# A change to a kernel

A Trainium2 kernel in Tile for eight cores. Each change is traced through the code before it is run; then its result is given, and at the end why.

## The inputs

From the reference program:

~~~python
D_MODEL = 1024
BATCH = 1
SEQ = 256
DEPTH = 1
N_MIXERS = 4
NORM_EPS = 1e-6
NEG_INF = -1e30
F32 = jnp.float32
MOBA_HEADS = 16
MOBA_HEAD_DIM = D_MODEL // MOBA_HEADS
MOBA_BLOCK = 256
MOBA_TOPK = 3
MOBA_Q_CHUNK = 16
RWKV_HEAD_DIM = 64
RWKV_HEADS = D_MODEL // RWKV_HEAD_DIM
RWKV_DECAY_LORA = 64
RWKV_AAA_LORA = 64
RWKV_GATE_LORA = 160
RWKV_GN_EPS = 64e-5
RWKV_N_MIX = 6
SSD_D_INNER = 2 * D_MODEL
SSD_HEAD_DIM = 64
SSD_HEADS = SSD_D_INNER // SSD_HEAD_DIM
SSD_GROUPS = 4
SSD_STATE = 128
SSD_CONV = 4
SSD_CHUNK = 128
SSD_CONV_DIM = SSD_D_INNER + 2 * SSD_GROUPS * SSD_STATE
SSD_IN_DIM = SSD_D_INNER + SSD_CONV_DIM + SSD_HEADS
SSD_NORM_EPS = 1e-5
CONF_KERNEL = 31
CONF_LN_EPS = 1e-5
D_FF = 2816
FFN_CONV = 3
kernel_name = 'hybrid_moba_rwkv7_ssd_conformer'
~~~

The reference program's inputs, by name, type and shape, before any split over the cores:

~~~text
x: bfloat16 [1, 256, 1024]
norm_mix: bfloat16 [1, 1024]
norm_ffn: bfloat16 [1, 1024]
norm_final: bfloat16 [1024]
ffn_w_up: bfloat16 [1, 1024, 5632]
ffn_conv_w: bfloat16 [1, 3, 5632]
ffn_conv_b: bfloat16 [1, 5632]
ffn_w_down: bfloat16 [1, 2816, 1024]
moba_w_qkv: bfloat16 [1, 1024, 3072]
moba_w_o: bfloat16 [1, 1024, 1024]
rwkv_mu: bfloat16 [0, 6, 1024]
rwkv_w_rkv: bfloat16 [0, 3, 1024, 1024]
rwkv_w0: bfloat16 [0, 1024]
rwkv_w1: bfloat16 [0, 1024, 64]
rwkv_w2: bfloat16 [0, 64, 1024]
rwkv_a0: bfloat16 [0, 1024]
rwkv_a1: bfloat16 [0, 1024, 64]
rwkv_a2: bfloat16 [0, 64, 1024]
rwkv_g1: bfloat16 [0, 1024, 160]
rwkv_g2: bfloat16 [0, 160, 1024]
rwkv_k_k: bfloat16 [0, 1024]
rwkv_k_a: bfloat16 [0, 1024]
rwkv_r_k: bfloat16 [0, 16, 64]
rwkv_gn_w: bfloat16 [0, 1024]
rwkv_gn_b: bfloat16 [0, 1024]
rwkv_w_o: bfloat16 [0, 1024, 1024]
ssd_w_in: bfloat16 [0, 1024, 5152]
ssd_conv_w: bfloat16 [0, 4, 3072]
ssd_conv_b: bfloat16 [0, 3072]
ssd_dt_bias: bfloat16 [0, 32]
ssd_a_log: bfloat16 [0, 32]
ssd_d: bfloat16 [0, 32]
ssd_norm_w: bfloat16 [0, 2048]
ssd_w_out: bfloat16 [0, 2048, 1024]
conf_w_pw1: bfloat16 [0, 1024, 2048]
conf_b_pw1: bfloat16 [0, 2048]
conf_dw_w: bfloat16 [0, 31, 1024]
conf_dw_b: bfloat16 [0, 1024]
conf_ln_w: bfloat16 [0, 1024]
conf_ln_b: bfloat16 [0, 1024]
conf_w_pw2: bfloat16 [0, 1024, 1024]
conf_b_pw2: bfloat16 [0, 1024]
~~~

## The kernel

This version passes the check below.

~~~python
import concourse.bass as bass
from concourse import mybir
from concourse.masks import make_identity
RG = [list(range(8))]
BF = mybir.dt.bfloat16
F16 = mybir.dt.float16
F32 = mybir.dt.float32
ALU = mybir.AluOpType
AF = mybir.ActivationFunctionType
AX = mybir.AxisListType
ET = mybir.EngineType
FT = [(0, 128), (128, 128), (256, 96)]
FS = 352
DFF = 2816
EPS = 1e-6
SEPS = 1024 * EPS
def input_shard_spec():
    c8 = ("core_a", "core_b", "hbm")
    return {
        "moba_w_o": (None, None, c8),
        "ffn_w_down": (None, None, c8),
    }
def kernel(tc, ins, outs):
    nc = tc.nc
    out = outs[0][0]
    x = ins["x"][0]
    wqkv = ins["moba_w_qkv"][0]
    wo = ins["moba_w_o"][0]
    wup = ins["ffn_w_up"][0]
    wdn = ins["ffn_w_down"][0]
    cw = ins["ffn_conv_w"][0].rearrange("j (g f) -> (j g) f", g=2)
    cb = ins["ffn_conv_b"][0].rearrange("(g f) -> g f", g=2)
    with tc.sbuf_pool(name="sb", bufs=1) as sb, tc.psum_pool(name="ps", bufs=1) as ps:
        oall = [sb.tile([128, 8, 128], BF, name=f"oall{b}") for b in range(2)]
        xall = [sb.tile([128, 8, 128], BF, name=f"xall{b}") for b in range(2)]
        sall = [sb.tile([128, 8, 1], F32, name=f"sall{b}") for b in range(2)]
        hall = [[sb.tile([128, 8, 128], BF, name=f"hall{b}{t}") for t in range(3)] for b in range(2)]
        tall = [sb.tile([128, 8, 1], F32, name=f"tall{b}") for b in range(2)]
        yall = [sb.tile([128, 8, 128], BF, name=f"yall{b}") for b in range(2)]
        shared = [t[:] for t in (*oall, *xall, *sall, *tall, *yall)]
        shared += [hall[b][t][0:fn] for b in range(2) for t, (f0, fn) in enumerate(FT)]
        with tc.manual_schedule(engines={ET.PE, ET.Activation, ET.DVE, ET.Pool, ET.SP}), \
                tc.collective(replica_groups=RG, shared_outs=shared, sems=24) as cc:
            sems = list(cc.sems)
            def gather(dst, src):
                r = sems.pop()
                inc = cc.remote_dma_broadcast_einops(dst, src, remote_sem=r, repeat="R p f -> S p R f")
                cc.wait_inc(r, inc, acquire=[dst])
            x_sb = [sb.tile([128, 1024], BF, name=f"x_sb{b}") for b in range(2)]
            nc.sync.dma_start(out=x_sb[0][:], in_=x[0:128, :])
            nc.scalar.dma_start(out=x_sb[1][:], in_=x[128:256, :])
            rows = sb.tile([8, 128], BF, name="rows")
            nc.scalar.dma_start(out=rows[:], in_=ins["norm_mix"][0].rearrange("(k p) -> k p", p=128))
            pid = nc.sync.partition_id()
            w_sb = [sb.tile([128, 8, 128], BF, name=f"w{i}_sb") for i in range(3)]
            def load_w(i):
                nc.sync.dma_start(
                    out=w_sb[i][:],
                    in_=wqkv[:, bass.ds(pid * 128 + i * 1024, 128)].rearrange("(k p) e -> p k e", p=128))
            load_w(1)
            for h in range(2):
                nc.sync.dma_start(
                    out=w_sb[0][:, 4 * h:4 * h + 4, :],
                    in_=wqkv[512 * h:512 * h + 512, bass.ds(pid * 128, 128)].rearrange("(k p) e -> p k e", p=128))
            crow = sb.tile([8, FS], BF, name="crow")
            nc.sync.dma_start(out=crow[0:6, :], in_=cw[:, bass.ds(pid * FS, FS)])
            nc.sync.dma_start(out=crow[6:8, :], in_=cb[:, bass.ds(pid * FS, FS)])
            load_w(2)
            wo_sb = sb.tile([128, 8, 128], BF, name="wo_sb")
            nc.sync.dma_start(out=wo_sb[:], in_=wo.rearrange("(k p) c -> p k c", p=128))
            row2 = sb.tile([1, 2, 128], BF, name="row2")
            nc.sync.dma_start(out=row2[:, 0, :], in_=ins["norm_ffn"][0:1, bass.ds(pid * 128, 128)])
            nc.sync.dma_start(out=row2[:, 1, :], in_=ins["norm_final"][bass.ds(pid * 128, 128)].unsqueeze(0))
            wup_sb = sb.tile([128, 8, 2, FS], BF, name="wup_sb")
            def load_up(h, g):
                nc.sync.dma_start(
                    out=wup_sb[:, 2 * h:2 * h + 2, g, :],
                    in_=wup[256 * h:256 * h + 256, bass.ds(pid * FS + g * DFF, FS)].rearrange("(k p) e -> p k e", p=128))
            for q in range(4):
                load_up(q, 0)
            load_up(0, 1)
            def gated_up(q):
                nc.gpsimd.memset(wup_sb[0:1, 2 * q:2 * q + 1, 1, 0:2], 0.0)
                load_up(q, 1)
            wdn_sb = [sb.tile([128, 8, 128], BF, name=f"wdn_sb{t}") for t in range(3)]
            wdr = wdn.rearrange("(r f) c -> f r c", r=8)
            def load_dn(pieces):
                for t, h in pieces:
                    f0, fn = FT[t]
                    nc.gpsimd.memset(wdn_sb[t][0:1, 4 * h:4 * h + 4, 0:2], 0.0)
                    nc.sync.dma_start(out=wdn_sb[t][0:fn, 4 * h:4 * h + 4], in_=wdr[f0:f0 + fn, 4 * h:4 * h + 4])
            dum = sb.tile([128, 128], BF, name="dum")
            nc.vector.memset(dum[:], 0.0)
            tiny = sb.tile([1, 8], F32, name="tiny")
            nc.vector.memset(tiny[:], 0.0)
            identb = sb.tile([128, 128], BF, name="identb")
            make_identity(nc, identb[:])
            half = sb.tile([128, 2], F32, name="half")
            nc.gpsimd.memset(half[:], -0.5)
            epst = sb.tile([128, 1], F32, name="epst")
            nc.gpsimd.memset(epst[:], SEPS)
            mask = sb.tile([128, 2, 128], BF, name="mask")
            nc.gpsimd.memset(mask[:], 0.0)
            nc.gpsimd.affine_select(
                out=mask[:, 1, :], in_=mask[:, 1, :], compare_op=ALU.is_ge, fill=-1e30,
                base=0, pattern=[[-1, 128]], channel_multiplier=1)
            nc.scalar.activation(out=tiny[:, 1:2], in_=tiny[:, 0:1], func=AF.Exp)
            onesb = sb.tile([128, 1], BF, name="onesb")
            nc.vector.memset(onesb[:], 1.0)
            ones16 = sb.tile([128, 128], F16, name="ones16")
            nc.vector.memset(ones16[:], 1.0)
            u_sb = sb.tile([128, 3, 2, 258], BF, name="u_sb")
            nc.vector.memset(u_sb[:, :, :, 0:2], 0.0)
            ident16 = sb.tile([128, 128], F16, name="ident16")
            nc.vector.tensor_copy(ident16[:], identb[:])
            onesr = sb.tile([1, 128], BF, name="onesr")
            nc.vector.memset(onesr[:], 1.0)
            def warm(n, tag, name):
                d = ps.tile([128, 128], F32, name=name, tag=tag)
                for _ in range(n):
                    nc.tensor.matmul(d[:], lhsT=dum[:], rhs=dum[:], start=True, stop=True)
            pid_t = nc.tensor.partition_id()
            warm(14, "p7", "wm0")
            tps = [ps.tile([128, 2, 2, 128], BF, name=f"tp{kk}", tag=f"p{kk}") for kk in range(4)]
            gp = ps.tile([128, 8], BF, name="gp", tag="p4")
            for b in range(2):
                for k in range(8):
                    nc.tensor.transpose(tps[k // 2][:, k % 2, b, :], x_sb[b][:, k * 128:(k + 1) * 128], identb[:])
                if b == 0:
                    nc.tensor.transpose(gp[:], rows[:], identb[0:8, 0:8])
            gT = sb.tile([128, 8], F32, name="gT")
            junk = sb.tile([128, 2, 512], BF, name="junk")
            ss = sb.tile([128, 2, 2], F32, name="ss")
            ms = sb.tile([128, 2], F32, name="ms")
            rs = sb.tile([128, 2], F32, name="rs")
            dg = sb.tile([128, 2, 128], F16, name="dg")
            for b in range(2):
                nc.scalar.activation(out=junk[:, 0, :], in_=x_sb[b][:, 0:512], func=AF.Square, scale=2.0 ** -9,
                                     accum_out=ss[:, b, 0:1])
                nc.vector.scalar_tensor_tensor(
                    out=junk[:, 1, :], in0=x_sb[b][:, 512:1024], scalar=2.0 ** -18, in1=x_sb[b][:, 512:1024],
                    op0=ALU.mult, op1=ALU.mult, accum_out=ss[:, b, 1:2])
            nc.vector.tensor_scalar(out=gT[:], in0=gp[:], scalar1=1.0 / 16, scalar2=None, op0=ALU.mult)
            for b in range(2):
                nc.vector.tensor_scalar(out=ms[:, b:b + 1], in0=ss[:, b, 0:1], scalar1=ss[:, b, 1:2], scalar2=SEPS * 2.0 ** -18,
                                        op0=ALU.add, op1=ALU.add)
            nc.gpsimd.tensor_tensor(out=rs[:], in0=ms[:], in1=half[:], op=ALU.pow)
            hT = sb.tile([128, 8, 256], F16, name="hT")
            def hev(k):
                src = tps[k // 2][:, k % 2].rearrange("p b s -> p (b s)")
                if k // 2 % 2 == 0:
                    nc.scalar.activation(out=hT[:, k, :], in_=src, func=AF.Copy, scale=gT[:, k:k + 1])
                else:
                    nc.vector.tensor_scalar(out=hT[:, k, :], in0=src, scalar1=gT[:, k:k + 1], scalar2=None, op0=ALU.mult)
            for k in (0, 1, 2, 3, 4, 5, 6):
                hev(k)
            for b in range(2):
                nc.vector.tensor_scalar(out=dg[:, b, :], in0=ident16[:], scalar1=rs[:, b:b + 1], scalar2=None, op0=ALU.mult)
            hev(7)
            kp = ps.tile([128, 256], F32, name="kp", tag="p5")[:]
            qp = ps.tile([128, 256], F32, name="qp", tag="p6")[:]
            rbp = ps.tile([128, 2, 128], F32, name="rbp", tag="p4")
            rb = sb.tile([128, 256], F32, name="rb")
            qT = sb.tile([128, 256], F16, name="qT")
            kT = sb.tile([128, 256], F16, name="kT")
            v_sb = sb.tile([128, 2, 128], BF, name="v_sb")
            sps = [[ps.tile([128, 128 + 128 * b], F32, name=f"sp{b}{h}", tag=f"p{2 * b + h}") for h in range(2)] for b in range(2)]
            def kmm(k):
                nc.tensor.matmul(kp, lhsT=w_sb[1][:, k, :], rhs=hT[:, k, :], start=k == 0, stop=k == 7)
            def qmm(k):
                nc.tensor.matmul(qp, lhsT=w_sb[0][:, k, :], rhs=hT[:, k, :], start=k == 0, stop=k == 7)
            def smask(b):
                for h in range(2):
                    nc.tensor.matmul(sps[b][h][:], lhsT=identb[:], rhs=mask[:, 1 - b:2, :].rearrange("p j k -> p (j k)"),
                                     start=True, stop=False)
            def score(b):
                for h in range(2):
                    hs = slice(64 * h, 64 * h + 64)
                    nc.tensor.matmul(sps[b][h][:], lhsT=qT[hs, 128 * b:128 * b + 128], rhs=kT[hs, 0:128 + 128 * b],
                                     start=False, stop=True)
            vp = [ps.tile([128, 128], F32, name=f"vp{b}", tag=["p7", "p4"][b]) for b in range(2)]
            def vmm(b):
                for k in range(8):
                    nc.tensor.matmul(vp[b][:], lhsT=hT[:, k, b * 128:(b + 1) * 128], rhs=w_sb[2][:, k, :],
                                     start=k == 0, stop=k == 7)
            for k in (0, 2, 3, 1, 6):
                kmm(k)
            qmm(0)
            qmm(2)
            kmm(4)
            qmm(3)
            qmm(1)
            kmm(5)
            nc.tensor.matmul(rbp[:].rearrange("p b s -> p (b s)"), lhsT=ones16[:],
                             rhs=dg[:].rearrange("p b s -> p (b s)"), start=True, stop=True)
            kmm(7)
            cp = ps.tile([128, 4, 8], BF, name="cp", tag="p7")
            for t, (f0, fn) in enumerate(FT):
                nc.tensor.transpose(cp[0:fn, t, :], crow[:, f0:f0 + fn], identb[0:8, 0:8])
            for k in range(4, 8):
                qmm(k)
            smask(0)
            smask(1)
            nc.scalar.copy(rb[:], rbp[:].rearrange("p b s -> p (b s)"))
            cTb = sb.tile([128, 3, 8], BF, name="cTb")
            nc.scalar.copy(cTb[:, 0:2, :], cp[:, 0:2, :])
            nc.scalar.copy(cTb[0:96, 2, :], cp[0:96, 2, :])
            cT = sb.tile([128, 3, 8], F32, name="cT")
            nc.scalar.copy(cT[:, 0:2, :], cTb[:, 0:2, :])
            nc.scalar.copy(cT[0:96, 2, :], cTb[0:96, 2, :])
            for b in range(2):
                bs = slice(128 * b, 128 * b + 128)
                nc.vector.tensor_tensor(out=kT[:, bs], in0=kp[:, bs], in1=rb[:, bs], op=ALU.mult)
                nc.vector.scalar_tensor_tensor(out=qT[:, bs], in0=qp[:, bs], scalar=0.125, in1=rb[:, bs], op0=ALU.mult, op1=ALU.mult)
                score(b)
                if b == 0:
                    vmm(0)
            diag = sb.tile([128, 3, 6, 128], BF, name="diag")
            def diags(t, eng):
                fn = FT[t][1]
                eng.tensor_tensor(out=diag[0:fn, t, :, 0:fn], in0=identb[0:fn, 0:fn].unsqueeze(1).broadcast_to([fn, 6, fn]),
                                        in1=cTb[0:fn, t, 0:6].unsqueeze(2).broadcast_to([fn, 6, fn]), op=ALU.mult)
            diags(0, nc.gpsimd)
            diags(1, nc.gpsimd)
            HS = [[slice(0, 64), slice(64, 128)], [slice(0, 128)]]
            P = [[sb.tile([128, 128 + 128 * b], F16, name=f"P{b}{h}") for h in range(2)] for b in range(2)]
            nm = sb.tile([128, 2, 2], F32, name="nm")
            l = sb.tile([128, 2, 2], F32, name="l")
            rl = sb.tile([128, 2, 2], F32, name="rl")
            PT = sb.tile([128, 3, 2, 128], BF, name="PT")
            oT = [sb.tile([128, 128], BF, name=f"oT{b}") for b in range(2)]
            def rmax(b, h):
                nc.vector.tensor_reduce(out=nm[:, b, h:h + 1], in_=sps[b][h][:], axis=AX.X, op=ALU.max, negate=True)
            def exps(b, h):
                nc.scalar.activation(out=P[b][h][:], in_=sps[b][h][:], func=AF.Exp, bias=nm[:, b, h:h + 1],
                                     accum_out=l[:, b, h:h + 1])
            def pnorm(b, h):
                nc.vector.reciprocal(out=rl[:, b, h:h + 1], in_=l[:, b, h:h + 1])
                nc.vector.tensor_scalar(out=P[b][h][:], in0=P[b][h][:], scalar1=rl[:, b, h:h + 1], scalar2=None, op0=ALU.mult)
            def ptr(b, h):
                pt = ps.tile([128, b + 1, 128], F16, name=f"pt{b}{h}", tag=f"p{2 * b + h}")
                for kb in range(b + 1):
                    nc.tensor.transpose(pt[:, kb, :], P[b][h][:, kb * 128:(kb + 1) * 128], ident16[:])
                return pt
            def pv(b):
                op = ps.tile([128, 128], F32, name=f"op{b}", tag=f"p{5 + b}")
                for h in range(2):
                    hs = slice(64 * h, 64 * h + 64)
                    for kb in range(b + 1):
                        nc.tensor.matmul(op[hs, :], lhsT=v_sb[:, kb, hs], rhs=PT[:, b + kb, h, :], start=kb == 0, stop=kb == b)
                for cs in HS[b]:
                    nc.vector.tensor_copy(oT[b][:, cs], op[:, cs])
                    gather(oall[b][:, :, cs], oT[b][:, cs])
            rmax(0, 0)
            rmax(0, 1)
            exps(0, 0)
            exps(0, 1)
            nc.scalar.activation(out=v_sb[:, 0, :], in_=vp[0][:], func=AF.Copy, scale=rs[:, 0:1])
            pnorm(0, 0)
            warm(6, "p5", "wmb")
            pt = ptr(0, 0)
            warm(3, "p6", "wmc")
            nc.scalar.copy(PT[:, 0, 0, :], pt[:, 0])
            pnorm(0, 1)
            rmax(1, 0)
            exps(1, 0)
            pt = ptr(0, 1)
            vmm(1)
            nc.vector.tensor_copy(PT[:, 0, 1, :], pt[:, 0])
            rmax(1, 1)
            pv(0)
            gated_up(1)
            gated_up(2)
            warm(3, "p7", "wma")
            cp2 = ps.tile([128, 130], F32, name="cp2", tag="p0")
            nc.tensor.matmul(cp2[:, 0:1], lhsT=row2[:, 0, :], rhs=onesr[:, 0:1], start=True, stop=True)
            nc.tensor.matmul(cp2[:, 2:130], lhsT=onesr[:], rhs=row2[:, 1, :], start=True, stop=True, skip_group_check=True)
            g2 = sb.tile([128, 1], F32, name="g2")
            gf = sb.tile([128, 128], F32, name="gf")
            nc.vector.tensor_copy(g2[:], cp2[:, 0:1])
            pnorm(1, 0)
            pt10 = ptr(1, 0)
            exps(1, 1)
            nc.scalar.activation(out=tiny[:, 2:3], in_=tiny[:, 0:1], func=AF.Silu)
            nc.scalar.activation(out=v_sb[:, 1, :], in_=vp[1][:], func=AF.Copy, scale=rs[:, 1:2])
            nc.vector.tensor_copy(PT[:, 1:3, 0, :], pt10[:])
            pnorm(1, 1)
            pt11 = ptr(1, 1)
            nc.vector.tensor_copy(PT[:, 1:3, 1, :], pt11[:])
            x1T = [sb.tile([128, 128], BF, name=f"x1T{b}") for b in range(2)]
            x1g = [sb.tile([128, 128], BF, name=f"x1g{b}") for b in range(2)]
            sq = sb.tile([128, 2, 128], BF, name="sq")
            s1 = [sb.tile([128, 1], F32, name=f"s1{b}") for b in range(2)]
            def project_mm(b, cs):
                n = cs.stop - cs.start
                x1p = ps.tile([128, n], F32, name=f"x1p{b}{cs.start}", tag=["p5", "p6", "p7"][2 if cs.start else b])
                nc.tensor.matmul(x1p[:], lhsT=x_sb[b][:, bass.ds(pid_t * 128, 128)], rhs=identb[:, cs], start=True, stop=False)
                for k in range(8):
                    nc.tensor.matmul(x1p[:], lhsT=wo_sb[:, k, :], rhs=oall[b][:, k, cs], start=False, stop=k == 7)
                return x1p
            def project_ev(b, cs, x1p):
                nc.vector.tensor_scalar(out=x1g[b][:, cs], in0=x1p[:], scalar1=g2[:], scalar2=None, op0=ALU.mult)
                gather(xall[b][:, :, cs], x1g[b][:, cs])
                nc.scalar.activation(out=sq[:, b, cs], in_=x1p[:], func=AF.Square)
            def project_sv(b, cs, x1p):
                nc.scalar.copy(x1T[b][:, cs], x1p[:])
            def partial(b):
                s1p = ps.tile([128, 1], F32, name=f"s1p{b}", tag=f"p{2 + b}")
                nc.tensor.matmul(s1p[:], lhsT=sq[:, b, :], rhs=onesb[:], start=True, stop=True)
                nc.scalar.activation(out=s1[b][:], in_=s1p[:], func=AF.Copy, bias=SEPS / 8)
                gather(sall[b][:], s1[b][:])
            nc.scalar.activation(out=gf[:], in_=cp2[:, 2:130], func=AF.Copy, scale=32.0)
            warm(4, "p1", "wm1")
            xp = []
            for cs in HS[0]:
                xp.append(project_mm(0, cs))
                project_ev(0, cs, xp[-1])
            for cs, x1p in zip(HS[0], xp):
                project_sv(0, cs, x1p)
            warm(8, "p1", "wm2")
            partial(0)
            pv(1)
            gated_up(3)
            diags(2, nc.vector)
            load_dn([(0, 0), (0, 1)])
            warm(6, "p1", "wm3")
            hid = sb.tile([128, 3, 256], BF, name="hid")
            sg = sb.tile([128, 3, 256], F32, name="sg")
            rb2 = [sb.tile([128, 128], F32, name=f"rb2{b}") for b in range(2)]
            dg2 = sb.tile([128, 2, 128], F16, name="dg2")
            st = sb.tile([128, 2, 2], F32, name="st")
            ups = {}
            def up_g(b, t, g):
                f0, fn = FT[t]
                if g == 0:
                    ups[b, t] = ps.tile([128, 2, 128], F32, name=f"up{b}{t}", tag=f"p{t}")
                for k in range(8):
                    nc.tensor.matmul(ups[b, t][0:fn, g, :], lhsT=wup_sb[:, k, g, f0:f0 + fn], rhs=xall[b][:, k, :],
                                     start=k == 0, stop=k == 7)
            def up(b, t):
                up_g(b, t, 0)
                up_g(b, t, 1)
            def stat(b):
                nc.vector.tensor_reduce(out=st[:, b, 0:1], in_=sall[b][:, :, 0], axis=AX.X, op=ALU.add)
                nc.gpsimd.tensor_tensor(out=st[:, b, 1:2], in0=st[:, b, 0:1], in1=half[:, 0:1], op=ALU.pow)
            def sdiag(b):
                nc.vector.tensor_scalar(out=dg2[:, b, :], in0=ident16[:], scalar1=st[:, b, 1:2], scalar2=32.0,
                                        op0=ALU.mult, op1=ALU.mult)
            def bcast(b):
                rp = ps.tile([128, 128], F32, name=f"rp{b}", tag="p4")
                nc.tensor.matmul(rp[:], lhsT=ones16[:], rhs=dg2[:, b, :], start=True, stop=True)
                nc.scalar.copy(rb2[b][:], rp[:])
            def evac(b, t):
                fn = FT[t][1]
                nc.vector.tensor_tensor(out=u_sb[0:fn, t, :, 2 + 128 * b:130 + 128 * b], in0=ups[b, t][0:fn],
                                        in1=rb2[b][0:fn, :].unsqueeze(1).broadcast_to([fn, 2, 128]), op=ALU.mult)
            cvs = {}
            def conv(b, t):
                fn = FT[t][1]
                c = ps.tile([128, 2, 128], F32, name=f"cv{b}{t}", tag=[["p7", "p3"], ["p3", "p7"], ["p7", "p0"]][t][b])
                for g in range(2):
                    for j in range(3):
                        nc.tensor.matmul(c[0:fn, g, :], lhsT=diag[0:fn, t, 2 * j + g, 0:fn],
                                         rhs=u_sb[0:fn, t, g, 128 * b + j:128 * b + j + 128], start=j == 0, stop=j == 2)
                cvs[b, t] = c
            def gate(b, t):
                fn = FT[t][1]
                c = cvs[b, t]
                bs = slice(128 * b, 128 * b + 128)
                nc.scalar.activation(out=sg[0:fn, t, bs], in_=c[0:fn, 0, :], func=AF.Silu, bias=cT[0:fn, t, 6:7])
                nc.vector.scalar_tensor_tensor(out=hid[0:fn, t, bs], in0=c[0:fn, 1, :], scalar=cT[0:fn, t, 7:8],
                                               in1=sg[0:fn, t, bs], op0=ALU.add, op1=ALU.mult)
                gather(hall[b][t][0:fn], hid[0:fn, t, bs])
            acc = [[sb.tile([128, 128], F32, name=f"acc{t}{g}") for g in range(2)] for t in range(3)]
            def tap(b, t, g):
                fn = FT[t][1]
                nc.scalar.activation(out=acc[t][g][0:fn], in_=u_sb[0:fn, t, g, 128 * b:128 * b + 128], func=AF.Identity,
                                     scale=cT[0:fn, t, g:g + 1], bias=cT[0:fn, t, 6 + g:7 + g])
            def madd(b, t, g, j):
                fn = FT[t][1]
                nc.vector.scalar_tensor_tensor(
                    out=acc[t][g][0:fn], in0=u_sb[0:fn, t, g, 128 * b + j:128 * b + j + 128],
                    scalar=cT[0:fn, t, 2 * j + g:2 * j + g + 1], in1=acc[t][g][0:fn], op0=ALU.mult, op1=ALU.add)
            def gsilu(b, t):
                fn = FT[t][1]
                nc.scalar.activation(out=sg[0:fn, t, 128 * b:128 * b + 128], in_=acc[t][0][0:fn], func=AF.Silu)
            def gmul(b, t):
                fn = FT[t][1]
                bs = slice(128 * b, 128 * b + 128)
                nc.vector.tensor_tensor(out=hid[0:fn, t, bs], in0=acc[t][1][0:fn], in1=sg[0:fn, t, bs], op=ALU.mult)
                gather(hall[b][t][0:fn], hid[0:fn, t, bs])
            yps, yss = {}, {}
            def down(b, t):
                fn = FT[t][1]
                if t == 0:
                    yps[b] = ps.tile([128, 128], F32, name=f"yp{b}", tag=f"p{5 + b}")
                    nc.tensor.matmul(yps[b][:], lhsT=x1T[b][:], rhs=identb[:], start=True, stop=False)
                for r in range(8):
                    nc.tensor.matmul(yps[b][:], lhsT=hall[b][t][0:fn, r, :], rhs=wdn_sb[t][0:fn, r, :], start=False,
                                     stop=t == 2 and r == 7)
            def yout(b):
                yj = sb.tile([128, 128], F32, name=f"yj{b}")
                ys = sb.tile([128, 4], F32, name=f"ys{b}")
                yg = sb.tile([128, 128], BF, name=f"yg{b}")
                nc.scalar.activation(out=yj[:], in_=yps[b][:], func=AF.Square, accum_out=ys[:, 0:1])
                gather(tall[b][:], ys[:, 0:1])
                nc.vector.tensor_tensor(out=yg[:], in0=yps[b][:], in1=gf[:], op=ALU.mult)
                gather(yall[b][:], yg[:])
                yss[b] = ys
            def total(b):
                ys = yss[b]
                nc.vector.tensor_reduce(out=ys[:, 1:2], in_=tall[b][:, :, 0], axis=AX.X, op=ALU.add)
                nc.scalar.activation(out=ys[:, 2:3], in_=ys[:, 1:2], func=AF.Sqrt, bias=epst[:])
            def final(b):
                ys = yss[b]
                nc.vector.reciprocal(out=ys[:, 3:4], in_=ys[:, 2:3])
                yf = sb.tile([128, 1024], BF, name=f"yf{b}")
                nc.vector.tensor_scalar(out=yf[:], in0=yall[b][:].rearrange("p r c -> p (r c)"), scalar1=ys[:, 3:4], scalar2=None,
                                        op0=ALU.mult)
                nc.sync.dma_start(out=out[b * 128:b * 128 + 128, :], in_=yf[:])
            stat(0)
            sdiag(0)
            up_g(0, 0, 0)
            up_g(0, 1, 0)
            up_g(0, 2, 0)
            bcast(0)
            xp1 = project_mm(1, HS[1][0])
            project_ev(1, HS[1][0], xp1)
            project_sv(1, HS[1][0], xp1)
            up_g(0, 0, 1)
            evac(0, 0)
            up_g(0, 1, 1)
            partial(1)
            load_dn([(1, 0), (1, 1), (2, 0), (2, 1)])
            tap(0, 0, 0)
            tap(0, 0, 1)
            evac(0, 1)
            madd(0, 0, 0, 1)
            stat(1)
            madd(0, 0, 1, 1)
            madd(0, 0, 0, 2)
            tap(0, 1, 0)
            tap(0, 1, 1)
            up_g(0, 2, 1)
            evac(0, 2)
            gsilu(0, 0)
            sdiag(1)
            madd(0, 0, 1, 2)
            gmul(0, 0)
            up(1, 0)
            conv(0, 2)
            bcast(1)
            madd(0, 1, 0, 1)
            madd(0, 1, 1, 1)
            evac(1, 0)
            madd(0, 1, 0, 2)
            gate(0, 2)
            gsilu(0, 1)
            madd(0, 1, 1, 2)
            gmul(0, 1)
            up(1, 1)
            evac(1, 1)
            up(1, 2)
            conv(1, 0)
            evac(1, 2)
            gate(1, 0)
            conv(1, 1)
            gate(1, 1)
            conv(1, 2)
            gate(1, 2)
            down(0, 0)
            down(0, 1)
            down(0, 2)
            yout(0)
            nc.scalar.activation(out=tiny[:, 3:4], in_=tiny[:, 0:1], func=AF.Sqrt)
            down(1, 0)
            down(1, 1)
            down(1, 2)
            yout(1)
            total(0)
            total(1)
            final(0)
            final(1)
~~~

## The check

Each version is built for the chip and then run in the instruction-level simulator with its race detector on. The run must end, and the outputs must be finite and agree with the reference within bounds. A version can fail by a data race, a semaphore race, a deadlock, NaN or inf, wrong values, a read of memory that it has not written, or a refusal by the build. The simulator fills memory that was never written with NaN and refuses most reads of bytes that still belong to an earlier tile. Tile gives a tile its slot at its first write; tiles of one tag take their slots in the order in which the code first writes them, while other ready work may be reordered; a deadlock over slots is found when the kernel is built.

## Change 1, to the kernel above

~~~diff
--- before.py
+++ after.py
@@ -277,15 +277,18 @@
             nc.tensor.matmul(cp2[:, 2:130], lhsT=onesr[:], rhs=row2[:, 1, :], start=True, stop=True, skip_group_check=True)
             g2 = sb.tile([128, 1], F32, name="g2")
             gf = sb.tile([128, 128], F32, name="gf")
-            nc.vector.tensor_copy(g2[:], cp2[:, 0:1])
-            pnorm(1, 0)
-            pt10 = ptr(1, 0)
             exps(1, 1)
             nc.scalar.activation(out=tiny[:, 2:3], in_=tiny[:, 0:1], func=AF.Silu)
             nc.scalar.activation(out=v_sb[:, 1, :], in_=vp[1][:], func=AF.Copy, scale=rs[:, 1:2])
+            warm(5, "p1", "wm1")
+            for h in range(2):
+                nc.vector.reciprocal(out=rl[:, 1, h:h + 1], in_=l[:, 1, h:h + 1])
+            for h in range(2):
+                nc.vector.tensor_scalar(out=P[1][h][:], in0=P[1][h][:], scalar1=rl[:, 1, h:h + 1], scalar2=None, op0=ALU.mult)
+            nc.vector.tensor_copy(g2[:], cp2[:, 0:1])
+            pt10 = ptr(1, 0)
+            pt11 = ptr(1, 1)
             nc.vector.tensor_copy(PT[:, 1:3, 0, :], pt10[:])
-            pnorm(1, 1)
-            pt11 = ptr(1, 1)
             nc.vector.tensor_copy(PT[:, 1:3, 1, :], pt11[:])
             x1T = [sb.tile([128, 128], BF, name=f"x1T{b}") for b in range(2)]
             x1g = [sb.tile([128, 128], BF, name=f"x1g{b}") for b in range(2)]
@@ -310,16 +313,15 @@
                 nc.scalar.activation(out=s1[b][:], in_=s1p[:], func=AF.Copy, bias=SEPS / 8)
                 gather(sall[b][:], s1[b][:])
             nc.scalar.activation(out=gf[:], in_=cp2[:, 2:130], func=AF.Copy, scale=32.0)
-            warm(4, "p1", "wm1")
             xp = []
             for cs in HS[0]:
                 xp.append(project_mm(0, cs))
                 project_ev(0, cs, xp[-1])
             for cs, x1p in zip(HS[0], xp):
                 project_sv(0, cs, x1p)
-            warm(8, "p1", "wm2")
+            pv(1)
+            warm(5, "p1", "wm2")
             partial(0)
-            pv(1)
             gated_up(3)
             diags(2, nc.vector)
             load_dn([(0, 0), (0, 1)])
@@ -422,11 +424,11 @@
             sdiag(0)
             up_g(0, 0, 0)
             up_g(0, 1, 0)
-            up_g(0, 2, 0)
-            bcast(0)
             xp1 = project_mm(1, HS[1][0])
             project_ev(1, HS[1][0], xp1)
             project_sv(1, HS[1][0], xp1)
+            up_g(0, 2, 0)
+            bcast(0)
             up_g(0, 0, 1)
             evac(0, 0)
             up_g(0, 1, 1)
@@ -457,9 +459,9 @@
             gate(0, 2)
             gsilu(0, 1)
             madd(0, 1, 1, 2)
-            gmul(0, 1)
             up(1, 1)
             evac(1, 1)
+            gmul(0, 1)
             up(1, 2)
             conv(1, 0)
             evac(1, 2)
~~~

### Trace

1. The hunks, in order.
 - Hunk 1: on DVE, both reciprocals of `rl[:, 1, :]` come first, then both scalings of `P[1]`, then the `g2` copy. `exps(1, 1)`, the Silu and the `v_sb[:, 1]` copy are now written before them. `warm(5, "p1", "wm1")` precedes `pt10` (p2) and `pt11` (p3).
 - Hunk 2: the old `wm1` of 4 goes. `pv(1)` (p6, `oall[1]`) moves before `wm2` (p1, now 5) and `partial(0)` (p2, `sall[0]`).
 - Hunk 3: `up_g(0, 2, 0)` (p2) and `bcast(0)` (p4, `rb2[0]`) move after `project_mm(1)`, its evacuation and its copy.
 - Hunk 4: `gmul(0, 1)` moves after `up(1, 1)` and `evac(1, 1)`.

2. Are the inputs of the regrouped normalisation written in time? `l[:, 1, 0:1]` comes from `exps(1, 0)`, written before `ptr(0, 1)`. `l[:, 1, 1:2]` comes from `exps(1, 1)`, now directly above. For h=0 the reciprocal writes column 0 and the scaling reads column 0; h=1 does the same with column 1. `nm[:, 1, 1]` came from `rmax(1, 1)` before `pv(0)`. The Trainium skill's VectorE page warns that DRAIN does not make a same-engine read-after-write safe, so a semaphore is needed between reciprocal and scaling. No raw semaphore is written here; Tile tracks the `rl` dependency and emits the wait, and `manual_schedule` shows no removal of that tracking.

3. Do the transposes take banks still in use? p2 holds `sps[1][0]`, whose readers `rmax(1, 0)` and `exps(1, 0)` precede `pt10`. p3 holds `sps[1][1]`, whose readers `rmax(1, 1)` and `exps(1, 1)` precede `pt11`. PE writes `pt11` in p3 while DVE may read `pt10` in p2, which are different banks. `pt10` is `[128, 2, 128]` F16, 512 bytes, inside one bank. Both PT copies remain, covering `PT[:, 1:3, 0]` and `PT[:, 1:3, 1]`, before `pv(1)` reads indices 1 and 2.

4. Can `wm1` on p1 stall PE in a cycle? The prior p1 tile is `pt01`, read by the `PT[:, 0, 1, :]` copy before `pv(0)`. That copy needs nothing later on PE. The p1 sequence is then wm1, wm2, wm3, up01, with no reader for the warm tiles. The name `wm1` occurs once, since the old call is removed. No cycle.

5. `cp2` on p0 now lives longer for `g2`. Its readers are the DVE copy `g2[:]` and the ACT copy `gf`. Both stand before `up_g(0, 0, 0)`, the next p0 tile, and neither needs it. They share one bank across two engines; Tile's bank tracking serialises them. `g2` is written before `project_ev(0, ...)` reads it.

6. Does moving `pv(1)` ahead of `partial(0)` close a loop across cores? `pv(1)` needs `v_sb` slots 0 and 1 and PT, all local and earlier. Its p6 predecessor is `wmc`, unread. `partial(0)` needs both halves of `sq[:, 0]`, written by ACT in the two `project_ev` calls, and p2, whose `pt10` was copied. No input of `pv(1)` depends on `sall[0]`. Every core emits the same order, so the popped semaphores match: 2+1 for oall, 2+1 for xall, 2 sall, 6 hall, 2 tall and 2 yall make 18 of 24.

7. Hunk 3: `project_mm(1)` writes x1p1 on p6 after the oT[1] copy of op1, and reads `oall[1]`, sent by `pv(1)` on every core before any of its waits. On DVE `stat(0)` and `sdiag(0)` precede `project_ev(1)`; they need `sall[0]`, sent already. `up_g(0, 2, 0)` then takes p2 after the ACT read of s1p0. `bcast(0)` takes p4 after vp1 was read into `v_sb[:, 1]`. `evac(0, 0)` still follows the write of `rb2[0]`. `up_g(0, 2, 1)` still follows the creation of `ups[0, 2]`.

8. Hunk 4: does `evac(1, 1)` overwrite what `gmul(0, 1)` needs? It writes `u_sb[:, 1, :, 130:258]`, while gmul reads `acc[1][1]` and `sg[:, 1, 0:128]`. Taps run only for b=0, t=0 and 1, so acc is not rewritten. The old madds read columns up to 129. `up(1, 1)` needs p1 free after `evac(0, 1)`, plus `xall[1]`; `rb2[1]` comes from the earlier `bcast(1)`. None awaits `hall[0][1]`, first read by `down(0, 1)`.

9. Weighing: no new operand kind, shape or gather destination appears; the sums per value are unchanged. The riskiest access is `pt11` written into p3 beside the DVE reads, closed by `exps(1, 1)` standing earlier and by separate tags. The remaining doubt is in the unseen remote-gather implementation. The forecast is a pass.

Verdict before the run: it passes the check (chance of passing: 94 in 100).

### Result

The version passed the check.

## Why change 1 passed

A near version read memory that it had not written, or went out of bounds:

~~~text
concourse.bass_interp.WorkerFailure: Worker process crashed during simulation: 1 (exit code 1), 2 (exit code 1), 3 (exit code 1), 4 (exit code 1), 5 (exit code 1), 6 (exit code 1), 7 (exit code 1), 8 (exit code 1)
Worker 1 raised RuntimeError: Attempt to read data for sbuf tensor l_315 (id: 65) accessed memory that's uninitialized
(The other workers' errors are in this exception's `raised`, and on stderr.)
~~~

From that version to this one:

~~~diff
--- before.py
+++ after.py
@@ -278,4 +278,8 @@
             g2 = sb.tile([128, 1], F32, name="g2")
             gf = sb.tile([128, 128], F32, name="gf")
+            exps(1, 1)
+            nc.scalar.activation(out=tiny[:, 2:3], in_=tiny[:, 0:1], func=AF.Silu)
+            nc.scalar.activation(out=v_sb[:, 1, :], in_=vp[1][:], func=AF.Copy, scale=rs[:, 1:2])
+            warm(5, "p1", "wm1")
             for h in range(2):
                 nc.vector.reciprocal(out=rl[:, 1, h:h + 1], in_=l[:, 1, h:h + 1])
@@ -283,8 +287,4 @@
                 nc.vector.tensor_scalar(out=P[1][h][:], in0=P[1][h][:], scalar1=rl[:, 1, h:h + 1], scalar2=None, op0=ALU.mult)
             nc.vector.tensor_copy(g2[:], cp2[:, 0:1])
-            exps(1, 1)
-            nc.scalar.activation(out=tiny[:, 2:3], in_=tiny[:, 0:1], func=AF.Silu)
-            nc.scalar.activation(out=v_sb[:, 1, :], in_=vp[1][:], func=AF.Copy, scale=rs[:, 1:2])
-            warm(5, "p1", "wm1")
             pt10 = ptr(1, 0)
             pt11 = ptr(1, 1)
~~~

The place most easily broken is the regrouped normalisation of `P[1]`. The first new loop runs `nc.vector.reciprocal(out=rl[:, 1, h:h + 1], in_=l[:, 1, h:h + 1])` for both h. Column h=0 of `l[:, 1]` is written by `exps(1, 0)`, well above. Column h=1 is written only by `exps(1, 1)`, through `accum_out=l[:, b, h:h + 1]`. The line that keeps the change right is `exps(1, 1)` standing above that loop.

The near version has the same loops but writes `exps(1, 1)` after them and after the `g2` copy. Its message says that sbuf tensor `l_315` was read while uninitialized; the only `l` column still unwritten there is `l[:, 1, 1:2]`, and the h=1 reciprocal is the only read of that column, so it is the read that the message reports. The deciding rule, from the message and the code, is that a read takes its dependency from writes already written in the program; a later write cannot feed it.

The other moves keep their producers first: `bcast(0)` still precedes `evac(0, 0)`, and `pv(1)` still follows both `PT` copies and precedes `project_mm(1, HS[1][0])`.

The trace in hindsight. The forecast was right. Step 2 decided it: it names `exps(1, 1)`, "now directly above", as the writer of `l[:, 1, 1:2]`, the exact tensor of the near version's message.

The count in step 6, "2+1 for oall, 2+1 for xall" up to "make 18 of 24", is right. `HS[0]` has two slices and `HS[1]` one, so 3 and 3; with 2 for sall, 6 for hall, 2 for tall and 2 for yall the terms add to 18. The pass settles, for the simulator, step 9's doubt over the unseen remote gather; it settles nothing about the chip.

To carry over. When per-half normalisations are merged into loops over both halves, check that the producer of every half's accumulator, here `exps(1, 1)` for `l[:, 1, 1:2]`, is written above the first loop that reads it.
